# A change to a kernel

A Trainium2 kernel in raw Bass. Each change is traced through the code before it is run; then its result is given, and at the end why.

## The inputs

From the reference program:

~~~python
D_MODEL = 1024
BATCH = 1
SEQ = 128
DEPTH = 1
DEC_BATCH = 1
DEC_SEQ = 2048
PAST_LEN = 128
GRID_W = 64
D_HYENA = 512
D_RET = 512
N_RET_HEADS = 4
RET_HEAD_DIM = D_RET // N_RET_HEADS
RET_CHUNK = 128
SHORT_CONV = 3
FILTER_EMB = 33
FILTER_HIDDEN = 64
N_EXPERTS = 16
EC_CAPACITY_FACTOR = 2
D_EXPERT = 1024
ROPE_BASE = 10000.0
EPS = 1e-6
IN_COLS = 3 * D_HYENA + 4 * D_RET + 2 * D_MODEL
kernel_name = "hybrid_hyena_retention_ec_dit_step"
F32 = jnp.float32
~~~

The reference program's inputs, by name, type and shape:

~~~text
x_prompt: float32 [1, 128, 1024]
x_sample: float32 [1, 2048, 1024]
state_ret_fwd: float32 [1, 1, 4, 128, 128]
state_ret_bwd: float32 [1, 1, 4, 128, 128]
c: float32 [1, 1024]
c_ctx: float32 [1024]
w_mod: float32 [1, 1024, 6144]
b_mod: float32 [1, 6144]
norm1_g: float32 [1, 1024]
w_in: float32 [1, 1024, 5632]
hy_conv_w: float32 [1, 3, 1536]
hy_conv_b: float32 [1, 1536]
hy_f_w1: float32 [1, 33, 64]
hy_f_b1: float32 [1, 64]
hy_f_freq: float32 [1, 64]
hy_f_w2: float32 [1, 64, 64]
hy_f_b2: float32 [1, 64]
hy_f_w3: float32 [1, 64, 1024]
hy_decay: float32 [1, 1024]
hy_bias: float32 [1, 512]
ret_decay_fwd: float32 [1, 4]
ret_decay_bwd: float32 [1, 4]
ret_gn_g: float32 [1, 512]
w_hy_o: float32 [1, 512, 1024]
w_ret_o: float32 [1, 512, 1024]
w_out: float32 [1, 1024, 1024]
norm2_g: float32 [1, 1024]
w_router: float32 [1, 1024, 16]
w_e_gate: float32 [1, 16, 1024, 1024]
w_e_up: float32 [1, 16, 1024, 1024]
w_e_down: float32 [1, 16, 1024, 1024]
norm_f_g: float32 [1024]
~~~

## The kernel

This version passes the check below. Parts that the changes do not touch are left out, as marked.

~~~python
import numpy as np
import concourse.bass as bass
from concourse import mybir
from contextlib import ExitStack
F32 = mybir.dt.float32
I32 = mybir.dt.int32
BF16 = mybir.dt.bfloat16
F32R = mybir.dt.float32r
ALU = mybir.AluOpType
ACT = mybir.ActivationFunctionType
AX = mybir.AxisListType
P = 128
DM = 1024
KT = DM // P
LAT, CTX = 2048, 128
NLAT = LAT // P
NT = NLAT + 1
TOK = LAT + CTX
DH = 512
CB = DH // P
HEADS, HD = 4, 128
NE, CAP, CCAP = 16, 2 * LAT // 16, 2 * CTX // 16
# ... lines 23 to 27 left out
class Steps:
    def __init__(self, sem, steps):
        self.sem = sem
        self.steps, self.k, self.next = list(steps), len(steps), 0
        assert len(set(self.steps)) == self.k
    def give(self, eng):
        eng.sem_inc(self.sem, 2 * self.k)
    def at(self, rnd, step):
        return (rnd + 2) * self.k + self.steps.index(step) + 1
    def inc(self, step):
        assert self.steps[self.next % self.k] == step, (self.steps[self.next % self.k], step)
        self.next += 1
        return self.sem, 1
# ... lines 41 to 55 left out
    sb = lambda n, sh, dt=F32: ctx.enter_context(nc.sbuf_tensor(f"{phase}_{n}", sh, dt))
    pb = lambda n, sh: ctx.enter_context(nc.psum_tensor(f"{phase}_{n}", sh, F32))
    def sem(n):
        s["own"].append(s["stack"].enter_context(nc.semaphore(f"{phase}_{n}")))
        return s["own"][-1]
# ... lines 61 to 64 left out
        for sem in each if isinstance(each, list) else [each]:
            sp.sem_inc(sem, HAD)
def retire(sp, s):
    for sem in s["last"]:
# ... lines 69 to 71 left out
def constants():
# ... lines 73 to 102 left out
    for p in range(PAIRS):
        for b in range(2):
# ... lines 105 to 109 left out
            rows = slice(64 * b, 64 * b + 64)
# ... lines 111 to 150 left out
def phase_filters(nc, d, s):
# ... lines 152 to 157 left out
    with ExitStack() as ctx:
        sb, pb, sem, counted = makers(nc, ctx, s, "filters")
# ... lines 160 to 193 left out
        PL = counted("pe_layer", [f"z{n}" for n in range(10)])
# ... lines 195 to 205 left out
        with nc.Block() as block:
# ... lines 207 to 261 left out
            def _(pe):
# ... lines 263 to 282 left out
                def taps_mm(p):
                    if p >= 2:
                        pe.wait_ge(VT.sem, VT.at(2 * p - 3, "taps"))
                    to = pt[2 * (p % 2):2 * (p % 2) + 2]
                    if p < NP:
                        for n in range(2):
                            at = 64 * (2 * p + n)
                            for h in range(2):
                                rows, out = slice(64 * h, 64 * h + 64), 64 * (h ^ n)
                                mm = pe.matmul(to[n][out:out + 64, :], hid2[rows, at:at + 64], w3[rows, :], start=True, stop=True)
                            mm.then_inc(*PT.inc("taps"))
                    else:
                        for n in range(2):
                            rows = slice(64 * n, 64 * n + 64)
                            pe.matmul(to[n], hid2[rows, LAT:TOK], w3[rows, :], start=True, stop=True).then_inc(*PT.inc("taps"))
# ... lines 298 to 486 left out
def layout(x):
# ... lines 488 to 496 left out
    o["w_hy"] = c(w[:, :, :1536].reshape(KT, P, 3, CB, P).transpose(3, 1, 2, 0, 4))
    o["w_qkvg"] = c(w[:, :, 1536:3584].reshape(KT, P, 4, 512).transpose(2, 1, 0, 3))
    o["w_gates"] = c(w[:, :, 3584:].transpose(1, 0, 2))
    o["conv"] = c(np.concatenate([x["hy_conv_w"][0], x["hy_conv_b"]], 0).reshape(4, 3, CB, P).transpose(2, 3, 1, 0))
# ... lines 501 to 509 left out
    o["w_hy_o"] = c(x["w_hy_o"][0].reshape(CB, P, DM).transpose(1, 0, 2))
    o["w_ret_o"] = c(x["w_ret_o"][0].reshape(CB, P, DM).transpose(1, 0, 2))
# ... lines 512 to 515 left out
    gate, up = (x[n][0].reshape(NE, KT, P, KT, P).transpose(0, 3, 2, 1, 4).reshape(NE, KT, P, DM)
                for n in ("w_e_gate", "w_e_up"))
    rows = {"g": gate, "u": up, "d": x["w_e_down"][0].reshape(NE, KT, P, DM)}
    o["w_stream"] = c(np.stack([rows[n[0]][:, int(n[1])] for n in STREAM], 1).reshape(NE * NS, P, DM))
    return o
# ... lines 521 to 526 stand in the diff
    s = {
        "own": [], "last": [], "stack": ExitStack(), "last_stack": ExitStack(),
        "ident": sb("ident", [P, P]),
        "lg": sb("log_decays", [P, 8]),
        "scale1": sb("scale1", [P, KT, 2]),
# ... lines 532 to 536 left out
        "open": [],
        "ld_w_early": [sem(f"ld_w_early{m}") for m in range(EARLY)],
        "ld_x_early": [sem(f"ld_x_early{h}") for h in range(2)],
        "ld_rope_early": [sem(f"ld_rope_early{h}") for h in range(2)],
    }
# ... lines 542 to 547 stand in the diff
    a, y, w, r, e = (tmp[:, n, :] for n in range(5))
    v.scalar_tensor_tensor(a, raw[:], -1.0, raw[:], ALU.mult, ALU.max).then_inc(done_v, 1)
    v.wait_ge(done_a, 1)
    v.tensor_scalar(w, y, 1.0, None, ALU.add).then_inc(done_v, 1)
    v.wait_ge(done_a, 2)
# ... lines 553 to 563 left out
    v.scalar_tensor_tensor(lg[:], raw[:], 0.0, e, ALU.min, ALU.subtract).then_inc(done_v, 1)
# ... lines 565 to 570 left out
def phase_tokens(nc, d, s):
    with ExitStack() as ctx:
        sb, pb, sem, counted = makers(nc, ctx, s, "tokens")
# ... lines 574 to 584 left out
        wh = sb("w_high", [P, 4, KT, 512], F32R)
        wl = sb("w_low", [P, 4, KT, 512], F32R)
# ... lines 587 to 590 left out
        hT = sb("hT", [P, KT, P])
# ... lines 592 to 596 left out
        raw = sb("raw", [P, 8])
# ... lines 598 to 625 left out
        with nc.Block() as block:
            @block.sync
            def _(sp):
                had(sp, hst, qst, vst, kst, sst)
                sp.dma_start(raw[:], d["ret_decay"].partition_broadcast(P)).then_inc(ldc, 16)
# ... lines 631 to 644 left out
                def stores(t, h, more):
# ... lines 646 to 648 left out
                    sp.dma_start(d["hT"][:, :, take(t * P, P)], hT[:]).then_inc(hst, 16)
# ... lines 650 to 827 left out
            def _(v):
# ... lines 829 to 831 left out
                def split(m):
# ... lines 833 to 836 left out
                    flat = lambda a: a[:, n, k:k + 2].rearrange("p a b -> p (a b)")
# ... lines 838 to 858 left out
                def turn(t, h, k, n, name):
# ... lines 860 to 868 left out
                    part = lambda a: a.rearrange("p (e g u c) -> p e g u c", e=HEADS, g=2, u=2)
# ... lines 870 to 874 left out
                    v.wait_ge(VB.sem, VB.at(t, name + "s2"))
# ... lines 876 to 949 left out
COLUMNS = [(436 * b, min(436, TOK - 436 * b)) for b in range(5)]
def place_of(token):
    return token + 1 if token < LAT else token + 3
def phase_hyena_in(nc, d, s):
    GR = N2 // 4
    NB = len(COLUMNS)
    with ExitStack() as ctx:
        sb, pb, sem, counted = makers(nc, ctx, s, "hyin")
# ... lines 958 to 961 left out
        raw = sb("w_hy", [P, KT, P])
# ... lines 963 to 965 left out
        wh = sb("w_high", [P, 2, KT, P], F32R)
        wl = sb("w_low", [P, 2, KT, P], F32R)
# ... lines 968 to 981 left out
        hld = [sem(f"ld_h{b}") for b in range(4)]
# ... lines 983 to 1007 left out
        with nc.Block() as block:
# ... lines 1009 to 1057 left out
            def _(pe):
# ... lines 1059 to 1075 left out
                def stage(i, g):
                    pe.wait_ge(VT.sem, VT.at(i, f"T{g}"))
                    pe.wait_ge(AS.sem, AS.at(i, f"S{g - 1}") if g else AS.at(i - 1, f"S{GR - 1}"))
                    for r in range(2):
                        rows = slice(K1 * r, K1 * r + K1)
# ... lines 1081 to 1086 left out
                for i in range(CB):
                    for m in range(3):
                        slot = (3 * i + m) % 2
                        pe.wait_ge(VW.sem, VW.at(i, f"w{m}"))
                        for b, (at, n) in enumerate(COLUMNS):
# ... lines 1092 to 1094 left out
                            to = pz[:, bank(i, m, b), 0:n]
# ... lines 1096 to 1109 left out
            def _(act):
# ... lines 1111 to 1146 left out
                for m in range(len(PIECES)):
                    act.wait_ge(hld[m % 4], 16 * (m // 4 + 1))
# ... lines 1149 to 1171 left out
            def _(v):
# ... lines 1173 to 1176 left out
                def split(i, m):
                    slot = (3 * i + m) % 2
                    v.wait_ge(AW.sem, AW.at(i, f"w{m}"))
                    flat = lambda a: a.rearrange("p a b -> p (a b)")
# ... lines 1181 to 1204 left out
                for m in range(len(PIECES)):
                    v.wait_ge(h_act, m + 1)
                    src, at = piece(m)
                    v.tensor_tensor(at(hl), src, at(hh).bitcast(F32), ALU.subtract).then_inc(h_dve, 1)
# ... lines 1209 to 1243 left out
def phase_middle(nc, d, s):
# ... lines 1245 to 1250 left out
    with ExitStack() as ctx:
        sb, pb, sem, counted = makers(nc, ctx, s, "middle")
# ... lines 1253 to 1258 left out
        yh = wide[:].rearrange("p h a c -> p h (a c)")
# ... lines 1260 to 1294 left out
        py, pcr, pcy = bank[:, 0:4, :], bank[:, 0:2, :], bank[:, 4, :]
# ... lines 1296 to 1304 left out
        sty = [sem(f"st_y{h}") for h in range(2)]
        cpe, cdv = sem("ctx_pe"), sem("ctx_dve")
        PH = counted("pe_out", [f"y{g}" for g in range(4)])
        VH = counted("dve_out", [f"y{g}" for g in range(4)])
        ldc = sem("ld_c5")
        ld = [sem(f"ld_chunk{m}") for m in range(SL)]
        st = [sem(f"st_yret{h}") for h in range(2)]
# ... lines 1312 to 1322 left out
        with nc.Block() as block:
            @block.sync
            def _(sp):
# ... lines 1326 to 1348 left out
                def load_x2(i):
                    if i >= 2:
                        sp.wait_ge(VH.sem, VH.at(i - 2, "y3"))
                    sp.dma_start(x2[:, i % 2, :], d["x2"][take(i, 1), :, 0:LAT]).then_inc(ldq[i % 2], 16)
                def load_q(i):
                    if i >= 2:
                        sp.wait_ge(PH.sem, PH.at(i - 2, "y3"))
                    sp.dma_start(qall[:, i % 2], d["qspec"][:, :, take(i * P, P)]).then_inc(ldq[i % 2], 16)
                def store_y(i):
                    sp.wait_ge(VH.sem, VH.at(i, "y3"))
                    sp.dma_start(d["yhy"][:, take(i, 1), 0:LAT], yh[:, i % 2, :]).then_inc(sty[i % 2], 16)
                for h in range(2):
                    sp.wait_ge(s["st_u"][h], s["st_counts"]["u"])
                sp.wait_ge(s["st_uctx"], s["st_counts"]["uctx"])
# ... lines 1363 to 1371 left out
                sp.wait_ge(s["st_x2"], s["st_counts"]["x2"])
# ... lines 1373 to 1376 left out
                for r in range(ROUNDS):
# ... lines 1378 to 1388 left out
                        for h in range(2):
                            sp.wait_ge(stp[h], 16 * PAIRS // 2 + HAD)
                        load_q(0)
                        load_q(1)
# ... lines 1393 to 1404 stand in the diff
            def _(pe):
                for steps in (PS, PB, PF, PO, PY, PH):
                    steps.give(pe)
                def front(t):
                    m = t % SL
                    pe.wait_ge(ldp[m], 48 * (t // SL + 1))
                    for b in range(2):
                        rows = slice(64 * b, 64 * b + 64)
                        pe.wait_ge(AS.sem, AS.at(t - 1, f"k{b}"))
                        mm = pe.matmul(pk[:, b, :], tg[rows, m, P:2 * P], ks[rows, m, :], start=True, stop=True)
                    mm.then_inc(*PS.inc("k"))
                    for b in range(2):
                        rows = slice(64 * b, 64 * b + 64)
                        pe.wait_ge(VS.sem, VS.at(t - 1, f"a{b}"))
                        mm = pe.matmul(pu[:, b, :], tg[rows, m, 0:P], us[rows, m, :], start=True, stop=True)
                    mm.then_inc(*PS.inc("u"))
                def back(t):
# ... lines 1422 to 1424 left out
                    for b in range(2):
                        rows = slice(64 * b, 64 * b + 64)
                        mm = pe.matmul(pq[rows, :], tg[:, m, 256 + 64 * b:320 + 64 * b], a[:, t % 2, b, :],
# ... lines 1428 to 1463 left out
                def hyena(i, groups):
                    h = i % 2
                    pe.wait_ge(ldq[h], 32 * (i // 2 + 1))
                    for g in groups:
                        pe.wait_ge(VH.sem, VH.at(i - 1, f"y{g}"))
# ... lines 1469 to 1471 left out
                        mm.then_inc(*PH.inc(f"y{g}"))
# ... lines 1473 to 1509 left out
            def _(act):
# ... lines 1511 to 1528 left out
                def copy(r):
# ... lines 1530 to 1534 left out
                    act.dma_start(d["yret"][:, :, take(chunk(r) * P, P)], yT[:, h]).then_inc(st[h], 16)
# ... lines 1536 to 1558 left out
            def _(v):
# ... lines 1560 to 1582 left out
                def norm(r):
# ... lines 1584 to 1588 left out
                    for e in range(HEADS):
                        cut = slice(P * e, P * e + P)
                        v.tensor_scalar(on[:, h, cut], pO[:, cut], mv[:, h, e, 0:1], rstd[:, h, e:e + 1],
                                        ALU.subtract, ALU.mult).then_inc(*VB.inc(f"n{e}"))
                    v.wait_ge(VB.sem, VB.at(r, "n3"))
                    v.tensor_tensor(y[:, h, :], on[:, h, :], gs[:, m, :], ALU.mult).then_inc(*VB.inc("y"))
                def hyena(i, groups):
# ... lines 1596 to 1599 left out
                    for g in groups:
                        v.wait_ge(PH.sem, PH.at(i, f"y{g}"))
                        v.tensor_tensor(by_n2(yh[:, h, :])[:, 8 * g:8 * g + 8, :],
                                        py[:, g, :].rearrange("p (b a) -> p b a", a=K1),
                                        by_n2(x2[:, h, :])[:, 8 * g:8 * g + 8, :], ALU.mult).then_inc(*VH.inc(f"y{g}"))
# ... lines 1605 to 1618 left out
                for r in range(ROUNDS):
# ... lines 1620 to 1628 left out
                    if r == DONE + 1:
# ... lines 1630 to 1633 left out
                        v.tensor_tensor(pr[:, 0, :], pr[:, 0, :], pr[:, 1, :], ALU.subtract).then_inc(cdv, 1)
# ... lines 1635 to 1650 left out
            def _(g):
# ... lines 1652 to 1662 left out
                def state(r):
                    m, h = r % SL, r % 2
                    g.wait_ge(GB.sem, GB.at(r - 1, "sum"))
                    g.wait_ge(PO.sem, PO.at(r - 1, "o"))
                    heads = lambda x: x.rearrange("p (e c) -> p e c", e=HEADS)
                    g.tensor_tensor(heads(back_state[:, 1 - h, :]), heads(back_state[:, h, :]),
                                    dec[:, 4:8].unsqueeze(2).broadcast_to([P, HEADS, P]), ALU.mult).then_inc(*GB.inc("decay"))
# ... lines 1670 to 1682 stand in the diff
    RING, YRING = 4, 3
    CHUNKS = 11
    A11, A12, A21, A22, S1, S2, S4 = range(7)
    S3 = A21
    PRODUCTS = [(A11, "b11"), (A12, "b21"), (S2, "t2"), (S1, "t1"), (S3, "t3"), (A22, "t4"), (S4, "b22")]
# ... lines 1688 to 1708 stand in the diff
        def out_a(p):
            return bank[:, p, 0:BW]
        def out_b(p):
            return bank[:, 2 + p, 0:BW]
# ... lines 1713 to 1736 stand in the diff
        def behind(r, n):
            r, n = (r, n - RING) if n >= RING else (r - 1, n - RING + CHUNKS)
            return r, f"s{n}1" if n < 7 else f"y{n - 7}"
        def y_slot(r, k):
            return (4 * r + k) % YRING
        with nc.Block() as block:
            @block.sync
# ... lines 1744 to 1752 stand in the diff
                def load_y(r, k):
                    at = tokens(r)[k % 2]
# ... lines 1755 to 1781 stand in the diff
                sp.wait_ge(y_dve, 1)
                projections(0, 1)
                for r in range(ROUNDS):
                    c, b = divmod(r, NB)
# ... lines 1786 to 1789 left out
                    if more:
                        sp.wait_ge(VH.sem, VH.at(r, "c1"))
                        if r < NB:
                            sp.wait_ge(GT.sem, GT.at(r, "t4"))
                        load_h(r + 1, "b11")
                        load_h(r + 1, "b21")
                    if r < NB:
                        for name in SUMMED:
                            sp.dma_start(d["row_sums"][r, SUMMED.index(name)], hT[name][:]).then_inc(tst[name], 16)
                    for name in SUMMED if more and r + 1 >= NB else ():
                        sp.wait_ge(VH.sem, VH.at(r, f"c{USE[name]}"))
                        load_sum(r + 1, name)
                    if more:
                        sp.wait_ge(VH.sem, VH.at(r, "c6"))
                        load_h(r + 1, "b22")
                        if r + 1 < NB:
                            sp.wait_ge(tst["t3"], 16 * r + 16)
                            load_h(r + 1, "b12")
                    if r == 1:
                        retire(sp, s)
                    sp.wait_ge(VH.sem, VH.at(r, "c7"))
                    load_y(r, 3)
                    for k in range(3) if more else ():
                        sp.wait_ge(VH.sem, VH.at(r, f"c{8 + k}"))
                        load_y(r + 1, k)
                    if b == 0 and c + 1 < QUARTERS:
                        for j in range(7):
                            sp.wait_ge(g_dve[j], c + 1)
                        for n in range(4):
                            gate_columns(c + 1, n)
                        sp.wait_ge(y_dve, 2 * c + 2)
                        projections(c + 1, 0)
                    for h in range(2):
                        sp.wait_ge(VM.sem, VM.at(r, f"a{h}"))
                        at = tokens(r)[h]
                        sp.dma_start(d["merged"][:, 2 * c:2 * c + 2, at:at + BW], m[:, 2 * h:2 * h + 2, :]).then_inc(st[h], 16)
                s["st_m"], s["st_counts"] = st, {"first": 16 * (ROUNDS - NB + 1) + HAD, "m": 16 * ROUNDS + HAD}
            @block.tensor
            def _(pe):
# ... lines 1829 to 1836 left out
                for r in range(ROUNDS):
                    c = r // NB
                    for j, (a, rows) in enumerate(PRODUCTS):
                        pe.wait_ge(g_dve[a], c + 1)
                        pe.wait_ge(VH.sem, VH.at(r, f"c{j}"))
                        w = (CHUNKS * r + j) % RING
                        for p in range(2):
# ... lines 1844 to 1864 left out
                            mm = split_products(out, w, (wh[:, a, p], wl[:, a, p]), j not in (0, 1, 3))
                            mm.then_inc(*PS.inc(f"s{j}{p}"))
                    for k in range(4):
                        if k % 2 == 0:
                            pe.wait_ge(y_dve, 2 * c + k // 2 + 1)
                        pe.wait_ge(VH.sem, VH.at(r, f"c{7 + k}"))
# ... lines 1871 to 1878 left out
                        w = (CHUNKS * r + 7 + k) % RING
                        for o in range(2):
                            mm = split_products(bank[:, YBANK[k] + o, 0:BW], w, (yh[:, k // 2, o], yl[:, k // 2, o]), False)
                        mm.then_inc(*PS.inc(f"y{k}"))
            @block.scalar
            def _(act):
                for steps in (AH, AC, AG):
                    steps.give(act)
                def split_rows(r, n):
                    w = (CHUNKS * r + n) % RING
                    if n < 7:
                        name = PRODUCTS[n][1]
                        if name not in SUMMED:
                            act.wait_ge(hld[name], 16 * r + 16)
                        elif r < NB:
                            act.wait_ge(GT.sem, GT.at(r, name))
                        else:
                            act.wait_ge(hld[name], 16 * (r - NB) + 16)
                        src = hT[name][:]
                    else:
                        act.wait_ge(yld[y_slot(r, n - 7)], 16 * ((4 * r + n - 7) // YRING) + 16)
                        src = y[:, y_slot(r, n - 7)]
                    freed, step = behind(r, n)
                    act.wait_ge(PS.sem, PS.at(freed, step))
                    act.activation(rh[:, w], src, ACT.Copy).then_inc(*AH.inc(f"c{n}"))
                def split_gates(c, a):
                    if a in SUMS:
# ... lines 1906 to 1912 stand in the diff
                    act.activation(yh[:, j].rearrange("p a b c -> p (a b c)"), yraw[:].rearrange("p a b c -> p (a b c)"),
                                   ACT.Copy).then_inc(y_act, 1)
                def copied(r, j, p):
                    name, slot, used = {0: ("p1", P1, "c11"), 2: ("v", V, "c12"), 4: ("u3", U3, "c22")}[j]
                    act.wait_ge(PS.sem, PS.at(r, f"s{j}{p}"))
                    act.wait_ge(VC.sem, VC.at(r - 1, f"{used}{p}"))
                    act.activation(copy[:, p, slot, :], out_a(p), ACT.Copy).then_inc(*AC.inc(f"{name}{p}"))
                def sigmoid(r, n, p):
                    if n == 0:
                        act.wait_ge(VC.sem, VC.at(r, f"c11{p}"))
                        at = gate[:, p, 0, :]
                        act.activation(at, at, ACT.Sigmoid).then_inc(*AG.inc(f"g0{p}"))
                    elif n == 1:
                        act.wait_ge(PS.sem, PS.at(r, f"s5{p}"))
                        act.wait_ge(VM.sem, VM.at(r - 1, ("m0", "r0")[p]))
                        act.activation(gate[:, p, 1, :], out_a(p), ACT.Sigmoid).then_inc(*AG.inc(f"g1{p}"))
                    else:
                        act.wait_ge(VC.sem, VC.at(r, f"c12{p}"))
                        at = gate[:, p, 2:4, :]
# ... lines 1932 to 1935 left out
                for r in range(ROUNDS):
                    c, b = divmod(r, NB)
                    for n in range(CHUNKS):
# ... lines 1939 to 1954 left out
                        if b == NB - 1 and c + 1 < QUARTERS:
# ... lines 1956 to 1964 left out
            def _(v):
                for steps in (VH, VC, VM):
                    steps.give(v)
                def split_rows(r, n):
                    w = (CHUNKS * r + n) % RING
                    src = hT[PRODUCTS[n][1]][:] if n < 7 else y[:, y_slot(r, n - 7)]
                    v.wait_ge(AH.sem, AH.at(r, f"c{n}"))
                    v.tensor_tensor(rl[:, w], src, rh[:, w].bitcast(F32), ALU.subtract).then_inc(*VH.inc(f"c{n}"))
# ... lines 1973 to 1979 stand in the diff
                    v.wait_ge(y_act, 2 * c + j + 1)
                    v.tensor_tensor(flat(yl[:, j]), flat(yraw[:]), flat(yh[:, j]).bitcast(F32), ALU.subtract).then_inc(y_dve, 1)
                def c11(r, p):
                    v.wait_ge(AC.sem, AC.at(r, f"p1{p}"))
                    v.wait_ge(PS.sem, PS.at(r, f"s1{p}"))
                    v.wait_ge(VM.sem, VM.at(r - 1, ("m0", "r0")[p]))
                    v.tensor_tensor(gate[:, p, 0, :], out_b(p), copy[:, p, P1, :], ALU.add).then_inc(*VC.inc(f"c11{p}"))
                def c22(r, p):
# ... lines 1988 to 1990 left out
                    v.tensor_tensor(gate[:, p, 3, :], out_d(p), copy[:, p, U3, :], ALU.add).then_inc(*VC.inc(f"c22{p}"))
                def c12(r, p):
# ... lines 1993 to 1995 left out
                    v.tensor_tensor(gate[:, p, 2, :], out_d(p), copy[:, p, V, :], ALU.add).then_inc(*VC.inc(f"c12{p}"))
                def merged(r, k):
                    h = k % 2
                    v.wait_ge(PS.sem, PS.at(r, f"y{k}"))
                    src = bank[:, YBANK[k]:YBANK[k] + 2, 0:BW]
                    if k < 2:
                        v.wait_ge(AG.sem, AG.at(r, f"g{h + 1}0"))
                        v.wait_ge(st[h], 16 * r + HAD)
                        v.tensor_tensor(m[:, 2 * h:2 * h + 2, :], src, gate[:, 0, 2 * h:2 * h + 2, :], ALU.mult)\
                         .then_inc(*VM.inc(f"m{h}"))
                    else:
                        v.wait_ge(AG.sem, AG.at(r, f"g{h + 1}1"))
                        v.wait_ge(VM.sem, VM.at(r, "a0") if h else VM.at(r - 1, "a1"))
                        v.tensor_tensor(part[:], src, gate[:, 1, 2 * h:2 * h + 2, :], ALU.mult).then_inc(*VM.inc(f"r{h}"))
# ... lines 2010 to 2032 stand in the diff
                    c, b = divmod(r, NB)
                    for n in range(CHUNKS):
                        ahead = (r, n + 3) if n + 3 < CHUNKS else (r + 1, n + 3 - CHUNKS)
                        if r == 0 and n + 3 < 7:
# ... lines 2037 to 2050 left out
                        if b == NB - 1 and c + 1 < QUARTERS:
                            if n < 7:
                                split_gates(c + 1, PRODUCTS[n][0])
                            if n == 8:
                                split_projections(c + 1, 0)
                        if b == 0 and c and n == 2:
# ... lines 2057 to 2063 stand in the diff
                    if r:
                        g.wait_ge(hld["b11"], 16 * r + 16)
                        g.wait_ge(hld["b12"], 16 * r + 16)
                        g.wait_ge(VH.sem, VH.at(r - 1, f"c{USE['t1']}"))
                        g.wait_ge(tst["t1"], 16 * r)
                        g.tensor_tensor(rows("t1"), rows("b12"), rows("b11"), ALU.subtract).then_inc(*GT.inc("t1"))
                        g.wait_ge(hld["b22"], 16 * r + 16)
# ... lines 2071 to 2079 stand in the diff
                        g.wait_ge(VH.sem, VH.at(r - 1, f"c{USE['t4']}"))
# ... lines 2081 to 2099 stand in the diff
def phase_out(nc, d, s):
    LOOP = NLAT - 2
    with ExitStack() as ctx:
        sb, pb, sem, counted = makers(nc, ctx, s, "out")
        row = sb("row", [P, 3, DM])
        x = sb("x6", [P, 2, DM])
        wh = sb("w_out_high", [P, KT, DM], F32R)
        wl = sb("w_out_low", [P, KT, DM], F32R)
# ... lines 2108 to 2111 left out
        part = sb("router_parts", [P, 2, P])
        gate = sb("gate1", [P, 2, DM])
# ... lines 2114 to 2119 left out
        t1 = sb("t1", [P, DM])
        junk = sb("junk6", [P, DM])
        hT = sb("h2T", [P, 2, KT, P])
# ... lines 2123 to 2140 left out
        PB, PQ, PR = counted("pe_turn", ["hT"]), counted("pe_router_parts", ["q"]), counted("pe_router", ["r"])
        AF, VF = counted("act_m", ["high"]), counted("dve_m", ["low"])
        AB, AQ, AR = counted("act_rows", ["sq", "std", "hT"]), counted("act_router_parts", ["q"]), counted("act_router", ["ex"])
# ... lines 2144 to 2147 left out
        with nc.Block() as block:
            @block.sync
            def _(sp):
# ... lines 2151 to 2170 left out
                for h in range(2):
                    sp.wait_ge(s["st_m"][h], s["st_counts"]["first"])
# ... lines 2173 to 2175 left out
                for h in range(2):
                    sp.wait_ge(s["st_m"][h], s["st_counts"]["m"])
# ... lines 2178 to 2207 left out
            def _(pe):
# ... lines 2209 to 2212 left out
                def front(t, h, k):
                    pe.wait_ge(AF.sem, AF.at(t, "high"))
                    pe.wait_ge(VF.sem, VF.at(t, "low"))
                    pe.wait_ge(VA.sem, VA.at(t - 2, "t1"))
# ... lines 2217 to 2224 left out
                def turn(t, h):
                    pe.wait_ge(VB.sem, VB.at(t, "h2"))
                    pe.wait_ge(AB.sem, AB.at(t - 1, "hT"))
                    pe.wait_ge(VB.sem, VB.at(t - 1, "hT"))
                    for q in range(KT):
                        mm = pe.transpose(tp[:, P * q:P * q + P], row[:, slot(t, h), P * q:P * q + P], s["ident"][:])
                    mm.then_inc(*PB.inc("hT"))
                def parts(t, h):
                    pe.wait_ge(VB.sem, VB.at(t, "hT"))
                    pe.wait_ge(AB.sem, AB.at(t, "hT"))
# ... lines 2235 to 2239 left out
                def router(t, h):
                    pe.wait_ge(AQ.sem, AQ.at(t, "q"))
                    pe.matmul(pr[:, h, 0:NE], part[:, h, :], fold[:], start=True, stop=True).then_inc(*PR.inc("r"))
# ... lines 2243 to 2262 left out
            def _(act):
# ... lines 2264 to 2279 left out
                def turned(t, h):
                    act.wait_ge(PB.sem, PB.at(t, "hT"))
                    act.wait_ge(PR.sem, PR.at(t - 2, "r"))
                    act.activation(hT[:, h, 0:4].rearrange("p a b -> p (a b)"), tp[:, 0:512], ACT.Copy)\
                       .then_inc(*AB.inc("hT"))
                def parts(t, h):
                    act.wait_ge(PQ.sem, PQ.at(t, "q"))
                    act.activation(part[:, h, :], pr[:, h, P:2 * P], ACT.Copy).then_inc(*AQ.inc("q"))
# ... lines 2288 to 2292 left out
                for j, (c, k) in enumerate(PIECES):
                    act.wait_ge(wld[j], 16)
                    act.activation(wh[:, k:k + 2, c:c + 512], w[:, k:k + 2, c:c + 512], ACT.Copy).then_inc(w_act, 1)
# ... lines 2296 to 2319 left out
            def _(v):
# ... lines 2321 to 2324 left out
                def front(t, h):
                    v.wait_ge(AF.sem, AF.at(t, "high"))
                    v.tensor_tensor(ml[:, h].rearrange("p a b -> p (a b)"), mT[:, h].rearrange("p a b -> p (a b)"), mh[:, h].rearrange("p a b -> p (a b)").bitcast(F32),
                                    ALU.subtract).then_inc(*VF.inc("low"))
# ... lines 2329 to 2331 left out
                for j, (c, k) in enumerate(PIECES):
                    v.wait_ge(w_act, j + 1)
                    v.tensor_tensor(wl[:, k:k + 2, c:c + 512], w[:, k:k + 2, c:c + 512],
                                    wh[:, k:k + 2, c:c + 512].bitcast(F32), ALU.subtract).then_inc(w_dve, 1)
# ... lines 2336 to 2340 left out
                def total(t, h, k, n):
                    v.wait_ge(PF.sem, PF.at(t, "o"))
                    v.tensor_tensor(t1[:], po[:, h, :], gate[:, n, :], ALU.mult).then_inc(*VA.inc("t1"))
                    v.wait_ge(ld[h], 16 * (k + 1))
                    v.wait_ge(VA.sem, VA.at(t, "t1"))
                    v.tensor_tensor(x[:, h, :], x[:, h, :], t1[:], ALU.add).then_inc(*VA.inc("x"))
# ... lines 2347 to 2357 left out
                    v.wait_ge(PB.sem, PB.at(t, "hT"))
                    v.wait_ge(PR.sem, PR.at(t - 2, "r"))
                    v.tensor_copy(hT[:, h, 4:8].rearrange("p a b -> p (a b)"), tp[:, 512:DM]).then_inc(*VB.inc("hT"))
# ... lines 2361 to 2400 left out
RINGS = {"gu": 4, "d": 4}
STAGES = {"gu": 4, "d": KT}
CUT = DM // 4
def place(name):
    return ("d", int(name[1])) if name[0] == "d" else ("gu", 2 * int(name[1]) + (name[0] == "u"))
# ... lines 2406 to 2408 left out
def phase_experts(nc, d, s):
    DIGITS = 15
    with ExitStack() as ctx:
        sb, pb, sem, counted = makers(nc, ctx, s, "experts")
        raw = {kind: sb(f"w_raw_{kind}", [P, STAGES[kind], DM]) for kind in STAGES}
        wh = {kind: sb(f"w_high_{kind}", [P, RINGS[kind], DM], F32R) for kind in RINGS}
        wl = {kind: sb(f"w_low_{kind}", [P, RINGS[kind], DM], F32R) for kind in RINGS}
# ... lines 2416 to 2503 left out
        BATCHES = [(0, 5), (5, 9), (9, 14), (14, NT)]
# ... lines 2505 to 2515 left out
        two = below[:].rearrange("p n c -> p (n c)").bitcast(F32)
# ... lines 2517 to 2532 left out
        with nc.Block() as block:
# ... lines 2534 to 2558 left out
            def _(pe):
# ... lines 2560 to 2621 left out
                def down(e, f):
# ... lines 2623 to 2627 left out
                    for n in range(4):
                        if first:
                            pe.wait_ge(VD.sem, VD.at(e - 1, f"d{n}"))
                        rows, cut = slice(P * (n // 2), P * (n // 2) + P), slice(512 * (n % 2), 512 * (n % 2) + 512)
# ... lines 2632 to 2680 left out
            def _(act):
# ... lines 2682 to 2694 left out
                def splits(e, f, more):
                    for at in range(3 * f + LEAD, 3 * f + LEAD + 3):
                        if at < NS or more:
                            r, to = ahead(e, at)
# ... lines 2699 to 2714 left out
                def roots(b):
                    t0, t1 = BATCHES[b]
# ... lines 2717 to 2762 left out
            def _(v):
# ... lines 2764 to 2813 left out
                done = lambda name: v.wait_ge(R1.sem, R1.at(0, name))
                for n, name in enumerate(("tl", "tc")):
                    v.tensor_scalar(parts(tie, n), parts(prob, n), t(n), None, ALU.is_equal).then_inc(*R1.inc(name))
                flat = lambda a, n: a[:].rearrange("p a b -> p (a b)")[:, 0:256] if n == 0 else a[:, 2, :]
# ... lines 2818 to 2904 left out
                    v.tensor_copy(sids[0:CCAP, h, 2:3], ids[0:CCAP, h, 2:3]).then_inc(*VK.inc("s2"))
# ... lines 2906 to 2908 left out
                def scaled(b):
                    t0, t1 = BATCHES[b]
# ... lines 2911 to 3119 left out
~~~

## The check

Each version is built for the chip and then run in the instruction-level simulator with its race detector on. The run must end, and the outputs must be finite and agree with the reference within bounds. A version can fail by a data race, a semaphore race, a deadlock, NaN or inf, wrong values, a read of memory that it has not written, or a refusal by the build. The simulator fills memory that was never written with NaN and refuses most reads of bytes that still belong to an earlier tile.

## Change 1, to the kernel above

~~~diff
--- before.py
+++ after.py
@@ -521,6 +521,15 @@
 EARLY = 8
 TILE_WORDS = 17 * 512
 PIECES = [(n, k) for n in range(4) for k in range(0, KT, 2)]
+MERGE_TOKENS = 272
+def merge_gates(sp, d, s, raw, c, n):
+    o, k = divmod(n, 2)
+    for p in range(2):
+        at = DM * p + P * (2 * c + o)
+        sp.dma_start(raw[n][:, p], d["w_gates"][:, KT // 2 * k:KT // 2 * k + KT // 2, at:at + P]).then_inc(s["ld_gates_early"][n], 16)
+def merge_rows(sp, d, s, name, at):
+    k = KT // 2 * (int(name[1]) - 1)
+    sp.dma_start(s["rows_early"][name][:], d["hT"][:, k:k + KT // 2, at:at + MERGE_TOKENS]).then_inc(s["ld_rows_early"][name], 16)
 def persistent(nc, ctx):
     sb = lambda n, sh, dt=F32: ctx.enter_context(nc.sbuf_tensor(n, sh, dt))
     sem = lambda n: ctx.enter_context(nc.semaphore(n))
@@ -542,6 +551,17 @@
     base = nc.sbuf_base
     s["w_early"] = nc.alloc_sbuf_tensor_at("w_early", [P, EARLY, 1024], F32, offset=base)
     s["x_early"] = nc.alloc_sbuf_tensor_at("x_early", [P, 2, DM], F32, offset=base + 4 * TILE_WORDS)
+    at = lambda n, sh, offset: nc.alloc_sbuf_tensor_at(f"merge_{n}", sh, F32, offset=base + offset)
+    half = [P, KT // 2, MERGE_TOKENS]
+    s["gates_early"] = at("gates", [P, 4, 2, KT // 2, P], 0)
+    s["sums_early"] = at("gates_sum", [P, 2, 2, KT // 2, P], 75776)
+    s["sum_early"] = at("gates_sum1", [P, 2, KT // 2, P], 105472)
+    s["rows_early"] = {n: at(f"rows_{n}", half, offset) for n, offset in
+                       (("b11", 16384), ("b21", 43008), ("b12", 47360), ("b22", 51712), ("t1", 92416), ("t2", 96768), ("t4", 101120))}
+    s["ld_gates_early"] = [sem(f"ld_gates_early{n}") for n in range(4)]
+    s["ld_rows_early"] = {n: sem(f"ld_rows_early_{n}") for n in ("b11", "b21", "b12", "b22")}
+    s["gates_summed"] = sem("gates_summed")
+    s["rows_summed"] = Steps(sem("rows_summed"), ["t1", "t2", "t3", "t4"])
     s["rope_early"] = nc.alloc_sbuf_tensor_at("rope_early", [P, 2, 512], F32, offset=base + 4 * (TILE_WORDS + 2 * DM))
     return s
 def log_decays_vector(v, lg, raw, tmp, done_a, done_v):
@@ -1393,12 +1413,19 @@
                     if r == DONE + 2:
                         sp.wait_ge(cdv, 7)
                         sp.dma_start(d["yhy"][:, :, LAT:TOK], yc[:]).then_inc(stx, 16)
+                        for n in range(4):
+                            merge_gates(sp, d, s, [s["gates_early"][:, a] for a in range(4)], 0, n)
+                        merge_rows(sp, d, s, "b11", 0)
                     if r in TURNS:
                         i = TURNS[r]
                         if i + 2 < CB:
                             load_q(i + 2)
                             load_x2(i + 2)
                         store_y(i)
+                        if i == 2:
+                            merge_rows(sp, d, s, "b12", TOK // 2)
+                            merge_rows(sp, d, s, "b22", TOK // 2)
+                            merge_rows(sp, d, s, "b21", 0)
                 s["st_context"], s["st_y"], s["st_yret"] = stx, sty, st
                 s["st_counts"] = {"y": 16 * CB // 2 + HAD, "yret": [16 * ((ROUNDS + 1 - h) // 2) + HAD for h in range(2)]}
             @block.tensor
@@ -1670,13 +1697,36 @@
                     g.wait_ge(GB.sem, GB.at(r, "decay"))
                     g.tensor_tensor(back_state[:, 1 - h, :], back_state[:, 1 - h, :], kvb[:, m, :], ALU.add)\
                      .then_inc(*GB.inc("sum"))
+                def merge_sums():
+                    a11, a21, a22 = (s["gates_early"][:, n].rearrange("p a b c -> p (a b c)") for n in (0, 2, 3))
+                    s1 = s["sum_early"][:].rearrange("p a b c -> p (a b c)")
+                    s2 = s["sums_early"][:, 0].rearrange("p a b c -> p (a b c)")
+                    rows = lambda n: s["rows_early"][n][:].rearrange("p a b -> p (a b)")
+                    done, steps = s["gates_summed"], s["rows_summed"]
+                    g.wait_ge(PH.sem, PH.at(2, "y3"))
+                    g.wait_ge(VH.sem, VH.at(2, "y3"))
+                    for n in (0, 2, 3):
+                        g.wait_ge(s["ld_gates_early"][n], 32)
+                    g.tensor_tensor(s1, a21, a22, ALU.add).then_inc(done, 1)
+                    g.wait_ge(done, 1)
+                    g.tensor_tensor(s2, s1, a11, ALU.subtract).then_inc(done, 1)
+                    for name in ("b11", "b12", "b22"):
+                        g.wait_ge(s["ld_rows_early"][name], 16)
+                    g.tensor_tensor(rows("t1"), rows("b12"), rows("b11"), ALU.subtract).then_inc(*steps.inc("t1"))
+                    g.wait_ge(steps.sem, steps.at(0, "t1"))
+                    g.tensor_tensor(rows("t2"), rows("b22"), rows("t1"), ALU.subtract).then_inc(*steps.inc("t2"))
+                    g.wait_ge(done, 2)
+                    g.tensor_tensor(a21, a11, a21, ALU.subtract).then_inc(done, 1)
+                    g.tensor_tensor(rows("b12"), rows("b22"), rows("b12"), ALU.subtract).then_inc(*steps.inc("t3"))
+                s["rows_summed"].give(g)
                 front(0)
                 for r in range(NLAT):
                     front(r + 1)
                     state(r)
+                merge_sums()
 BLOCKS = [(436 * b, min(436, TOK - 436 * b)) for b in range(5)]
 def phase_merge(nc, d, s):
-    BW, PAIR, QUARTERS = 272, TOK // 2, 4
+    BW, PAIR, QUARTERS = MERGE_TOKENS, TOK // 2, 4
     NB = PAIR // BW
     ROUNDS = QUARTERS * NB
     HK = KT // 2
@@ -1688,21 +1738,22 @@
     USE = {rows: n for n, (a, rows) in enumerate(PRODUCTS)}
     with ExitStack() as ctx:
         sb, pb, sem, counted = makers(nc, ctx, s, "merge")
-        y = sb("y6", [P, YRING, CB, BW])
-        yh = sb("w_y_high", [P, 2, 2, CB, P], F32R)
-        yl = sb("w_y_low", [P, 2, 2, CB, P], F32R)
-        wh = sb("w_gates_high", [P, 7, 2, HK, P], F32R)
-        wl = sb("w_gates_low", [P, 7, 2, HK, P], F32R)
-        raw = sb("w_gates", [P, 7, 2, HK, P])
-        rh = sb("rows_high", [P, RING, HK, BW], F32R)
-        rl = sb("rows_low", [P, RING, HK, BW], F32R)
-        hT = {n: sb(f"hT6_{n}", [P, HK, BW]) for n in ("b11", "b21", "b12", "b22", "t1", "t2", "t4")}
+        place = lambda n, sh, offset, dt=F32: nc.alloc_sbuf_tensor_at(f"merge_{n}", sh, dt, offset=offset)
+        raw = [s["gates_early"][:, n] for n in range(4)] + [s["sum_early"][:], s["sums_early"][:, 0], s["sums_early"][:, 1]]
+        hT = dict(s["rows_early"])
         hT["t3"] = hT["b12"]
-        copy = sb("sums", [P, 2, 3, BW])
-        gate = sb("gate", [P, 2, 4, BW])
-        yraw = sb("w_y", [P, 2, CB, P])
-        part = sb("part", [P, 2, BW])
-        m = sb("m6", [P, 4, BW])
+        y = place("y6", [P, YRING, CB, BW], 39552)
+        gate = place("gate", [P, 2, 4, BW], 52608)
+        part = place("part", [P, 2, BW], 74880)
+        yh = place("w_y_high", [P, 2, 2, CB, P], 78208, F32R)
+        yl = place("w_y_low", [P, 2, 2, CB, P], 86400, F32R)
+        copy = place("sums", [P, 2, 3, BW], 102784)
+        m = place("m6", [P, 4, BW], 128384)
+        rh = place("rows_high", [P, RING, HK, BW], 132736, F32R)
+        rl = place("rows_low", [P, RING, HK, BW], 150144, F32R)
+        wh = place("w_gates_high", [P, 7, 2, HK, P], 167552, F32R)
+        wl = place("w_gates_low", [P, 7, 2, HK, P], 196224, F32R)
+        yraw = place("w_y", [P, 2, CB, P], 224896)
         bank = pb("bank6", [P, 8, 512])
         V, P1, U3 = range(3)
         SUMMED = ["t1", "t2", "t3", "t4"]
@@ -1713,24 +1764,25 @@
         def out_d(p):
             return bank[:, 4 + p, 0:BW]
         YBANK = [6, 2, 4, 6]
-        gld = [sem(f"ld_gates{n}") for n in range(4)]
+        gld = s["ld_gates_early"]
         wld = sem("ld_wy")
-        hld = {n: sem(f"ld_hT_{n}") for n in ("b11", "b21", "b12", "b22", "t1", "t2", "t3", "t4")}
+        hld = {**s["ld_rows_early"], **{n: sem(f"ld_{n}") for n in SUMMED}}
         tst = {n: sem(f"st_{n}") for n in SUMMED}
         yld = [sem(f"ld_y{k}") for k in range(YRING)]
         st = [sem(f"st_m{h}") for h in range(2)]
-        w_sum = sem("gates_summed")
+        w_sum = s["gates_summed"]
         g_act = [sem(f"gates_high{j}") for j in range(7)]
         g_dve = [sem(f"gates_split{j}") for j in range(7)]
         y_act, y_dve = sem("wy_high"), sem("wy_split")
         SUMS = {S1: 1, S2: 2, S3: 3, S4: 4}
         PS = counted("pe_merge", [f"s{j}{p}" for j in range(7) for p in range(2)] + [f"y{k}" for k in range(4)])
         AH, VH = (counted(f"{e}_split_rows", [f"c{n}" for n in range(CHUNKS)]) for e in ("act", "dve"))
-        GT = counted("pool_rows", ["t1", "t2", "t3", "t4"])
+        GT = s["rows_summed"]
         AC = counted("act_sums", [f"{n}{p}" for n in ("p1", "v", "u3") for p in range(2)])
         AG = counted("act_gates", [f"g{n}{p}" for n in range(3) for p in range(2)])
         VC = counted("dve_sums6", ["c110", "c111", "c220", "c221", "c120", "c121"])
         VM = counted("dve_merge", ["m0", "m1", "r0", "a0", "r1", "a1"])
+        y_stored, yret_stored = s["st_counts"]["y"], s["st_counts"]["yret"]
         def tokens(r):
             at = BW * (r % NB)
             return at, PAIR + at
@@ -1744,9 +1796,7 @@
             def _(sp):
                 had(sp, st)
                 def load_h(r, name):
-                    k, t = int(name[1]) - 1, int(name[2]) - 1
-                    at = tokens(r)[t]
-                    sp.dma_start(hT[name][:], d["hT"][:, HK * k:HK * k + HK, at:at + BW]).then_inc(hld[name], 16)
+                    merge_rows(sp, d, s, name, tokens(r)[int(name[2]) - 1])
                 def load_sum(r, name):
                     sp.wait_ge(tst[name], 16 * NB)
                     sp.dma_start(hT[name][:], d["row_sums"][r % NB, SUMMED.index(name)]).then_inc(hld[name], 16)
@@ -1755,27 +1805,15 @@
                     sp.dma_start(y[:, y_slot(r, k)], d["yret" if k >= 2 else "yhy"][:, :, at:at + BW])\
                       .then_inc(yld[y_slot(r, k)], 16)
                 def gate_columns(c, n):
-                    o, k = divmod(n, 2)
-                    for p in range(2):
-                        at = DM * p + P * (2 * c + o)
-                        sp.dma_start(raw[:, (A11, A12, A21, A22)[n], p], d["w_gates"][:, HK * k:HK * k + HK, at:at + P])\
-                          .then_inc(gld[n], 16)
+                    merge_gates(sp, d, s, raw, c, n)
                 def projections(c, j):
                     for o in range(2):
                         at = P * (2 * c + o)
                         sp.dma_start(yraw[:, o], d[("w_hy_o", "w_ret_o")[j]][:, :, at:at + P]).then_inc(wld, 16)
-                gate_columns(0, 0)
-                load_h(0, "b11")
-                gate_columns(0, 1)
-                load_h(0, "b21")
-                load_h(0, "b12")
-                load_h(0, "b22")
-                gate_columns(0, 2)
-                gate_columns(0, 3)
                 sp.wait_ge(s["st_context"], 16)
                 for h in range(2):
-                    sp.wait_ge(s["st_y"][h], s["st_counts"]["y"])
-                    sp.wait_ge(s["st_yret"][h], s["st_counts"]["yret"][h])
+                    sp.wait_ge(s["st_y"][h], y_stored)
+                    sp.wait_ge(s["st_yret"][h], yret_stored[h])
                 projections(0, 0)
                 for k in range(3):
                     load_y(0, k)
@@ -1906,7 +1944,7 @@
                         act.wait_ge(w_sum, 4 * c + SUMS[a])
                     else:
                         act.wait_ge(gld[a], 32 * c + 32)
-                    act.activation(wh[:, a].rearrange("p a b c -> p (a b c)"), raw[:, a].rearrange("p a b c -> p (a b c)"),
+                    act.activation(wh[:, a].rearrange("p a b c -> p (a b c)"), raw[a].rearrange("p a b c -> p (a b c)"),
                                    ACT.Copy).then_inc(g_act[a], 1)
                 def split_projections(c, j):
                     act.wait_ge(wld, 64 * c + 32 * j + 32)
@@ -1973,7 +2011,7 @@
                 def split_gates(c, a):
                     flat = lambda t: t.rearrange("p a b c -> p (a b c)")
                     v.wait_ge(g_act[a], c + 1)
-                    v.tensor_tensor(flat(wl[:, a]), flat(raw[:, a]), flat(wh[:, a]).bitcast(F32), ALU.subtract)\
+                    v.tensor_tensor(flat(wl[:, a]), flat(raw[a]), flat(wh[:, a]).bitcast(F32), ALU.subtract)\
                      .then_inc(g_dve[a], 1)
                 def split_projections(c, j):
                     flat = lambda t: t.rearrange("p a b c -> p (a b c)")
@@ -2010,23 +2048,13 @@
                         v.wait_ge(VM.sem, VM.at(r, f"r{h}"))
                         v.tensor_tensor(m[:, 2 * h:2 * h + 2, :], m[:, 2 * h:2 * h + 2, :], part[:], ALU.add)\
                          .then_inc(*VM.inc(f"a{h}"))
-                def summed(to, one, two, op, *, ready):
-                    flat = lambda n: raw[:, n].rearrange("p a b c -> p (a b c)")
-                    for sem, value in ready:
-                        v.wait_ge(sem, value)
-                    v.tensor_tensor(flat(to), flat(one), flat(two), op).then_inc(w_sum, 1)
                 split_gates(0, A11)
                 split_rows(0, 0)
+                for h in range(2):
+                    v.wait_ge(s["st_y"][h], y_stored)
+                    v.wait_ge(s["st_yret"][h], yret_stored[h])
                 split_gates(0, A12)
                 split_rows(0, 1)
-                summed(S1, A21, A22, ALU.add, ready=((gld[A21], 32), (gld[A22], 32)))
-                summed(S2, S1, A11, ALU.subtract, ready=((w_sum, 1),))
-                v.wait_ge(hld["b11"], 16)
-                v.wait_ge(hld["b12"], 16)
-                v.tensor_tensor(hT["t1"][:], hT["b12"][:], hT["b11"][:], ALU.subtract).then_inc(*GT.inc("t1"))
-                v.wait_ge(hld["b22"], 16)
-                v.wait_ge(GT.sem, GT.at(0, "t1"))
-                v.tensor_tensor(hT["t2"][:], hT["b22"][:], hT["t1"][:], ALU.subtract).then_inc(*GT.inc("t2"))
                 split_gates(0, S2)
                 split_rows(0, 2)
                 for r in range(ROUNDS):
@@ -2057,7 +2085,6 @@
                             split_projections(c, 1)
             @block.gpsimd
             def _(g):
-                GT.give(g)
                 def rows(name):
                     return hT[name][:].rearrange("p a b -> p (a b)")
                 def row_sums(r):
@@ -2071,9 +2098,7 @@
                         g.wait_ge(GT.sem, GT.at(r, "t1"))
                         g.wait_ge(tst["t2"], 16 * r)
                         g.tensor_tensor(rows("t2"), rows("b22"), rows("t1"), ALU.subtract).then_inc(*GT.inc("t2"))
-                    else:
-                        g.wait_ge(GT.sem, GT.at(r, "t2"))
-                    g.tensor_tensor(rows("t3"), rows("b22"), rows("b12"), ALU.subtract).then_inc(*GT.inc("t3"))
+                        g.tensor_tensor(rows("t3"), rows("b22"), rows("b12"), ALU.subtract).then_inc(*GT.inc("t3"))
                     g.wait_ge(hld["b21"], 16 * r + 16)
                     g.wait_ge(GT.sem, GT.at(r, "t2"))
                     if r:
@@ -2081,19 +2106,20 @@
                         g.wait_ge(tst["t4"], 16 * r)
                     g.tensor_tensor(rows("t4"), rows("b21"), rows("t2"), ALU.subtract).then_inc(*GT.inc("t4"))
                 def gate_sums(c):
-                    flat = lambda n: raw[:, n].rearrange("p a b c -> p (a b c)")
+                    flat = lambda n: raw[n].rearrange("p a b c -> p (a b c)")
                     for n in range(4):
                         g.wait_ge(gld[n], 32 * c + 32)
                     if c:
                         g.tensor_tensor(flat(S1), flat(A21), flat(A22), ALU.add).then_inc(w_sum, 1)
                         g.wait_ge(w_sum, 4 * c + 1)
                         g.tensor_tensor(flat(S2), flat(S1), flat(A11), ALU.subtract).then_inc(w_sum, 1)
-                    g.wait_ge(w_sum, 4 * c + 2)
-                    g.tensor_tensor(flat(S3), flat(A11), flat(A21), ALU.subtract).then_inc(w_sum, 1)
+                        g.wait_ge(w_sum, 4 * c + 2)
+                        g.tensor_tensor(flat(S3), flat(A11), flat(A21), ALU.subtract).then_inc(w_sum, 1)
                     g.wait_ge(w_sum, 4 * c + 3)
                     g.tensor_tensor(flat(S4), flat(A12), flat(S2), ALU.subtract).then_inc(w_sum, 1)
+                row_sums(0)
                 gate_sums(0)
-                for r in range(NB):
+                for r in range(1, NB):
                     row_sums(r)
                 for c in range(1, QUARTERS):
                     gate_sums(c)
~~~

### Trace

1. The hunks in order.
 - Globals: `MERGE_TOKENS = 272`, `merge_gates`, `merge_rows`.
 - `persistent`: fixed-address tensors `gates_early`, `sums_early`, `sum_early`, `rows_early`; ten semaphores; `Steps` object `rows_summed`.
 - Middle sync queue: eight gate DMAs and b11 at `DONE + 2`; b12, b22, b21 after `store_y(2)`.
 - Middle pool: `merge_sums` (S1, S2, S3, t1, t2, t3 of round 0), plus `give`.
 - Merge: stack allocations become `place` at absolute offsets; `raw` becomes a list of seven; `gld`, `w_sum`, `GT` and four `hld` are the shared semaphores.
 - Merge sync queue: first loads removed, counts taken from saved names. Vector: sums removed, store waits added. Pool: t3 and S3 go under `if r` / `if c`, and `row_sums(0)` comes before `gate_sums(0)`.

2. Do the two address systems agree? Persistent tensors sit at `base + offset`, merge tensors at plain offsets. Relative sizes: gates 4·2·4·128·4 = 16384, so 0..16384; b11 ..20736; b21, b12, b22 fill 43008..56064; sums 75776..83968; t1, t2, t4 fill 92416..105472; sum1 ..109568. Absolute: y 39552..52608; gate ..61312; part 74880..77056; yh and yl 78208..94592; copy 102784..109312; m 128384..132736; rh ..150144; rl ..167552; wh ..196224; wl ..224896; yraw ..228992.

3. For no overlap, b11 below y requires base ≤ 18816, and yl below sums requires base ≥ 18816. With base 18816: b11 ends at 39552 = y; b22 ends at 74880 = part; sums are 94592..102784 = copy; sum1 ends at 128384 = m; gate ends at 61312 below b21 at 61824; copy ends at 109312 below t1 at 111232. Every edge meets. The base value is not printed, but six edges agree on it.

4. Does it fit? The end is 228992 bytes against 224 KiB = 229376, leaving 384. The Trainium skill gives 224 KiB active, with 16 KiB reserved for DMA scratch. The old list sums to 206592 bytes above base, or 225408 on base 18816, so the passing allocation already reached beyond 212992. The scratch therefore is not at the top, if this base is right.

5. Do `raw` indices match? `range(7)` gives A11=0, A12=1, A21=2, A22=3, S1=4, S2=5, S4=6. The list is four gates, `sum_early`, `sums_early[:, 0]`, `sums_early[:, 1]`. `merge_sums` takes gates 0, 2, 3 and writes S1 to sum1, S2 to sums 0, S3 to a21. The columns `DM * p + P * (2 * c + o)` are the old ones. The row helper gives b12 k=0 at 1088, b21 k=4 at 0, b22 k=4 at 1088, as `tokens(0)` did.

6. Are reads and overwrites in `merge_sums` ordered? Each gate semaphore gets two DMAs, 32 in total, and the wait is 32. S2 follows `wait_ge(done, 1)`. S3 overwrites a21 after `wait_ge(done, 2)`, hence after S1 read it. t2 waits for t1. t3 overwrites b12 after t2 was issued behind t1's completion, and t1 was b12's only other reader. All operands are SBUF float32, legal on GpSimd, and each core stays on its own partitions.

7. Do the counts continue? `rows_summed` has k = 4. `give` adds 8, then t1, t2, t3 reach 9, 10, 11; `row_sums(0)` adds only t4, 12, so the assert order t1..t4 holds. Round 1 reaches 13..16 and `GT.at(1, "t4")` = 3·4+4 = 16. `gates_summed` is 3 after the middle; `gate_sums(0)` waits for 3 and makes S4 the fourth. For c = 1 the counts are 5, 6, 7, 8. Act's `4 * c + SUMS[a]` agrees.

8. Do the load counts continue? First b11 load: 16, and round r waits for 16r+16. `load_h(r + 1, "b11")` supplies the next. Gate round c waits for 32c+32. The t semaphores remain separate for `load_sum`, with waits 16(r−NB)+16. Persistent semaphores come from `nc.semaphore` without entering `own`, so the printed retirement list does not name them.

9. Could the pool deadlock? `merge_sums` waits for hyena 2's y3 on PE and Vector, and for rows loaded after `store_y(2)`, which waits for the same Vector step. No wait points back to the pool's sums. In merge, t4 needs b21 and t2; S4 needs A12 and S2. No cycle; `row_sums(0)` before `gate_sums(0)` delays S4 only behind b21.

10. Removed Vector sums carried waits on gld, b11, b12, b22. They now stand in `merge_sums`; act's S2 split waits w_sum ≥ 2 and its row splits wait for GT t1 and t2. The sync engine's reload of b11 still waits `VH.at(r, "c1")` and `GT.at(r, "t4")`, and t4 follows t1 and t2 in completion through the explicit waits. T3's store also follows t4; pool instructions on one core's partitions run in order, so t3 lands before t4 on each.

11. `st_counts` is replaced while the sync block is traced, before Vector. `y_stored` and `yret_stored` were taken earlier, so the Vector waits hold the right numbers. Could retirement clear `st_y` under that wait? Vector waits before `split_rows(0, 1)`, whose c1 the sync engine awaits in round 0; `retire` runs at r == 1. Closed.

12. Do early middle loads land on live middle data? The gate loads follow `cdv >= 7`; the rows follow y3 of i = 2; the sums wait for both PE and Vector y3. The middle layout, lines 1253 to 1294, is left out, so which buffers lie there cannot be shown.

13. Could merge writes hit middle stores in flight? Vector writes only wl A11 and rl slot 0 before the added waits; y and yraw loads still wait for every store. Act writes wh, rh and copy without such a wait, but the sources' addresses are left out.

14. Could phase out overwrite `m` during its last store? m moved from 202240 to 109568 relative. Out's printed row, x, wh, wl fill 0..86016; lines 2108 to 2111 and the loads of 2173 to 2175, before the second `st_m` wait, are left out. If the raw output weights lie there and load first, that is a write over a store's source. The overlap is plausible, not established.

15. Weighing: arithmetic, counts, order and handover close. What remains is lifetime overlap across phases, which would be a data race (B). The riskiest new access is the b12, b22, b21 load beside hyena 3, placed behind `sp.wait_ge(VH.sem, VH.at(i, "y3"))`; next is the moved m. No printed line shows a fault, and the exact address fit suggests a worked-out layout. A pass is forecast, with a race the main alternative.

Verdict before the run: it passes the check (chance of passing: 57 in 100).

### Result

The version passed the check. It also gave the right result on a Trainium2 chip.

## Why change 1 passed

A near version failed with a data race:

~~~text
RaceCondition: Single-core race (core 0)
WRITE(merge_m6_8362) without proper synchronization with prior op WRITE(merge_gates_sum1_53) which is Pool instruction #155, but this WRITE is only synchronized with Pool instructions through #150.
Prior Instruction I-16093 :  PL TensorTensor wait:S[ld_gates_early3]>=64 out=[dt.float32@merge_gates_sum1_53_set:[[1024, 128], [1, 1024]]] in=[dt.float32@merge_gates_51_set+2048:[[4096, 128], [1, 1024]], dt.float32@merge_gates_51_set+3072:[[4096, 128], [1, 1024]]] op=AluOpType.add  update:S[gates_summed]++1
[cut]
~~~

From that version to this one:

~~~diff
--- before.py
+++ after.py
@@ -556,5 +556,5 @@
     s["gates_early"] = at("gates", [P, 4, 2, KT // 2, P], 0)
     s["sums_early"] = at("gates_sum", [P, 2, 2, KT // 2, P], 75776)
-    s["sum_early"] = at("gates_sum1", [P, 2, KT // 2, P], 109568)
+    s["sum_early"] = at("gates_sum1", [P, 2, KT // 2, P], 105472)
     s["rows_early"] = {n: at(f"rows_{n}", half, offset) for n, offset in
                        (("b11", 16384), ("b21", 43008), ("b12", 47360), ("b22", 51712), ("t1", 92416), ("t2", 96768), ("t4", 101120))}
~~~

The near version broke the layout where `s["sum_early"]`, placed relative to `base`, meets `m`, placed absolutely. In this version `sum_early` starts at 105472 and holds 2·4·128 floats, 4096 bytes, so it ends at 109568 above `base`. `m = place("m6", [P, 4, BW], 128384)` starts at 128384. A `base` of 18816, which step 3's two bounds force if those tensors share no byte, puts the end of `sum_early` at exactly 128384: the two touch and share nothing.

The near version put `sum_early` at 109568, so all 4096 bytes lay on the first part of `m`'s 4352. The message names that pair. A Pool add writes `merge_gates_sum1_53`; its `S[ld_gates_early3]>=64` is `32 * c + 32` for c = 1, so it is S1 of the second quarter. The Vector write of `merge_m6_8362` is synchronized with Pool only through #150, short of #155. `merged` waits for PS, AG, `st[h]` and, for the sums, VM; it has no wait for that S1.

The deciding rule comes from the code and the message: where two engines compute on tensors at hand-given addresses and at least one of them writes, the tensors need either disjoint bytes or accesses ordered by a wait, an explicit drain or a barrier. Here the offset 105472 alone supplies it. The chip run also gave the right result.

The trace in hindsight. Step 3 decided it: it derived `base` 18816 from two bounds and found "sum1 ends at 128384 = m", the edge that the near version broke. Its "Every edge meets" and "six edges agree" are false: five edges between the two systems meet exactly; gate ends 512 bytes below b21 and copy 1920 below t1. The other sums recount correctly: 228992 leaves 384 bytes, the old list is 206592, and counts 9 to 12 and 13 to 16 hold. The message's `>=64` agrees with step 8's 32c+32. Step 12's "the rows follow y3 of i = 2" is false for b11: `merge_rows(sp, d, s, "b11", 0)` stands at `DONE + 2` beside the gate loads, behind `cdv` only, and just b12, b22 and b21 follow y3. Steps 12, 13 and 14 rested on left-out lines; the pass shows no race reported at the early loads, the early merge writes or the moved `m`. Step 4's remark on the scratch stays an inference.

To carry over. When a change replaces allocation by hand-given offsets, some relative to a base and some absolute, compute every start and end in one frame and confirm that tensors live together share no byte, since semaphores kept per tensor need not order the accesses of two names on the same bytes.
